# A change to a kernel

A Trainium2 kernel in raw Bass. Each change is traced through the code before it is run; then its result is given, and at the end why.

## The inputs

From the reference program:

~~~python
D_MODEL = 2048
BATCH = 1
SEQ = 256
DEPTH = 1
CHUNK = 64
N_MIXERS = 2
N_RWKV = (DEPTH + N_MIXERS - 1) // N_MIXERS
N_MAMBA = DEPTH // N_MIXERS
RWKV_HEAD = 64
RWKV_HEADS = D_MODEL // RWKV_HEAD
LORA_DECAY = 96
LORA_ICLR = 96
LORA_VALUE = 64
LORA_GATE = 256
GN_EPS = 64e-5
SSM_INNER = 2 * D_MODEL
SSM_HEAD = 64
SSM_HEADS = SSM_INNER // SSM_HEAD
SSM_GROUPS = 8
SSM_HPG = SSM_HEADS // SSM_GROUPS
SSM_STATE = 128
SSM_CONV = 4
SSM_BC = SSM_GROUPS * SSM_STATE
SSM_CONV_DIM = SSM_INNER + 2 * SSM_BC
SSM_PROJ = SSM_INNER + SSM_CONV_DIM + SSM_HEADS
FFN_HIDDEN = 5504
FFN_CONV = 3
RMS_EPS = 1e-6
N_MOD = 6
ATTN_WIDTH = D_MODEL // 2
HEAD_DIM = 64
N_Q_HEADS = ATTN_WIDTH // HEAD_DIM
N_KV_HEADS = 2
GROUP = N_Q_HEADS // N_KV_HEADS
KV_WIDTH = N_KV_HEADS * HEAD_DIM
WINDOW = 128
BLOCK = 128
RNN_WIDTH = D_MODEL - ATTN_WIDTH
RNN_HEAD_DIM = 128
N_RNN_HEADS = RNN_WIDTH // RNN_HEAD_DIM
MIX_WIDTH = ATTN_WIDTH + RNN_WIDTH
D_FF = 4 * D_MODEL
EPS = 1e-6
def setup_inputs(seed=0):
    out = dict(first_inputs(seed))
    for name, value in second_inputs(seed + 1).items():
        if name != "x":
            out[name + "_2"] = value
    return out
def setup_inputs(seed=0):
    import zlib
    import numpy as np
    out = dict(_drawn_inputs(seed))
    spreads = {}
    factors = {'rwkv_w1': 3.418,
     'rwkv_w2': 3.391,
     'rwkv_a0': 2.79,
     'rwkv_ln_b': 8.0,
     'ffn_conv_b': 8.0,
     'rnn_lb_logits_2': 8.0,
     'rnn_norm_gain_2': 2.827,
     'attn_sinks_2': 2.728,
     'attn_out_gain_2': 3.177}
    for name, (base, spread) in spreads.items():
        noise = np.random.default_rng([zlib.crc32(name.encode()), seed]).standard_normal(out[name].shape)
        drawn = base * np.exp(spread * noise) if base else spread * noise
        out[name] = jnp.asarray(drawn.astype(out[name].dtype))
    for name, factor in factors.items():
        out[name] = (out[name] * factor).astype(out[name].dtype)
    return out
~~~

## The kernel

This version passes the check below. Parts that the changes do not touch are left out, as marked.

~~~python
from contextlib import ExitStack
import numpy as np
import concourse.bass as bass
from concourse import mybir
ALU = mybir.AluOpType
ACT = mybir.ActivationFunctionType
AX = mybir.AxisListType.X
F32 = mybir.dt.float32
FR = mybir.dt.float32r
U32 = mybir.dt.uint32
P = 128
T = 256
D = 2048
ND = D // P
# ... lines 15 to 38 left out
CST_FIELDS = [("ident", 128), ("ones", 128), ("blk", 128), ("gmask", 128), ("lmask", 384), ("istack", 64),
              ("slopes", 16), ("eps", 1), ("eps_head", 1)]
# ... lines 41 to 48 left out
class Tally(dict):
    def up(self, name, by=1):
        self[name] = self.get(name, 0) + by
# ... lines 52 to 76 left out
def two_blocks(nc, A):
    ctx = ExitStack()
    with ctx:
        def sem(name):
            return ctx.enter_context(nc.semaphore("s_" + name))
        def sb(stack, name, shape, dt=F32):
            return stack.enter_context(nc.sbuf_tensor(name, shape, dt))
# ... lines 84 to 94 left out
        def plan_gemm(W, segments, k_tiles):
            groups = []
            for segs in segments:
                width = sum(n for _, n in segs) * P
# ... lines 99 to 119 left out
        g_r, g_k, g_v = (plan_gemm(wr[0, i], quads, list(range(ND))) for i in range(3))
        g_o = plan_gemm(wo_, quads, list(range(ND)))
        thirds = [(0, 15), (15, 29), (29, 43)]
        g_f = []
        for a, b in thirds:
            segs = [[(i, min(2, b - i)), (NF + i, min(2, b - i))] for i in range(a, b, 2)]
            f1 = plan_gemm(A["ffn_w_in"][0], segs, list(range(ND)))
            g_f.append((f1, plan_gemm(A["ffn_w_out"][0], quads, list(range(a, b)))))
# ... lines 128 to 143 left out
        g_m = []
        for q in range(4):
            segs = [[(i, 4)] for i in range(16 * q, 16 * q + 16, 4)]
            f1 = plan_gemm(A["w_up_2"][0], segs, list(range(ND)))
            g_m.append((f1, plan_gemm(A["w_down_2"][0], quads, list(range(16 * q, 16 * q + 16)))))
# ... lines 149 to 151 left out
        stream[30:30] = flat(g_r)[1:2]
        stream[28:28] = flat(g_r)[0:1]
        rest = [x for piece in range(4, 12) for x in plan_ada(piece)]
        for n, c in enumerate(flat(g_r) + flat(g_k) + flat(g_v)):
            stream += [c] * (n > 1) + ([rest.pop(0)] if n % 16 in (3, 5, 7, 9, 11) or n == 45 else [])
        end_r = len(stream)
        stream += [rest.pop(0) for _ in range(24)]
# ... lines 159 to 161 left out
        for f1, f2 in g_f:
            stream += flat(f1)
# ... lines 164 to 169 left out
        for f1, f2 in g_m:
            stream += flat(f1) + flat(f2)
        end_m = len(stream)
        place = {c["number"]: i for i, c in enumerate(stream) if c["kind"] == "w"}
        gemms = [g_r, g_k, g_v, g_o] + [x for p in g_f for x in p] + [g_p, g_o2] + [x for p in g_m for x in p]
# ... lines 175 to 182 left out
        s_sq, s_sp, s_sqmm, s_rt, s_rst = sem("sq"), sem("sp"), sem("sqmm"), sem("rt"), sem("rst")
# ... lines 184 to 209 left out
        halves_of = [f"L{n}_{i}" for n in range(8) for i in range(2)]
# ... lines 211 to 214 left out
                   + "L6_0 L6_1 L7_0 L7_1 sq0 sq1 sq2 sq3 rt".split())
        gV = Steps(sem("gV"), "lb0 lb2 lb3 lbr lb4 lb5 ff ky fq e1 d0 d1 q1 k1".split()
                   + [x for n in range(MASKED) for x in (f"L{n}_0", f"L{n}_1", f"e{n + 2}", f"q{n + 2}", f"k{n + 2}")]
                   + "q7 k7 og0 og1 og2 og3 rs rc fin0 fin1 fin2 fin3".split())
        hP = Steps(sem("hP"), "sc tr av".split())
        hA = Steps(sem("hA"), "ex pr pt".split())
        hV = Steps(sem("hV"), "ss mx nm dn rc".split())
        tile_bank, tile_before, in_bank = [], [], {}
        by_age, done = [], Tally()
        for gm in gemms:
            if gm in (g_r, g_o, g_f[0][0], g_o2):
                by_age = list(range(7))
            if gm is g_p:
                by_age, bank6_read = [2, 3, 4, 5, 0, 1], in_bank[6]
                gm.sem, name = s_ps, "ps"
            elif gm in [f1 for f1, _ in g_f]:
                gm.sem, name = s_cv, "cv"
            elif gm in [f1 for f1, _ in g_m]:
                gm.sem, name = s_um, "um"
            elif gm in [f2 for _, f2 in g_f + g_m]:
                gm.sem, name = s_acc, "acc"
            else:
                gm.sem, name = s_ev, "ev"
            n = gm.tile_end - gm.tile0
            gm.at = done.up(name, n) - n
            for i in range(gm.tile0, gm.tile_end, 2):
                b = next(b for b in by_age if b < {g_p: 6, g_r: 5}.get(gm, 7))
                by_age.remove(b)
                by_age.append(b)
                tile_bank += [b, b]
                tile_before += [in_bank.get(b), None]
                in_bank[b] = gm.read_out(i + 2 - gm.tile0)
        def ada_half_no(number, k):
            return number + 1 if number < EARLY else EARLY + 2 * (number - EARLY) + k + 1
        def ada_cols(piece):
            return T + 8 * piece if 8 < piece < 10 else 0
        def ada_done(number):
            return ada_half_no(number, 1)
        chunk_done, n_used = {}, 0
        for gm in gemms:
            for g, chunks in enumerate(gm.groups):
                for ch in chunks:
                    if ch is chunks[-1]:
                        chunk_done[ch["number"]] = (s_tile, gm.base[g] + ch["width"] // P)
                    else:
                        n_used += 1
                        chunk_done[ch["number"]] = (s_used, n_used)
        X = sb(ctx, "X", [P, ND, T])
# ... lines 263 to 268 stand in the diff
        GB = sb(ctx, "GB", [P, 16])
        OMKA = GB
        RST = sb(ctx, "RST", [P, T])
        MX = sb(ctx, "MX", [P, 4, T])
        XX = sb(ctx, "XX", [P, 4, T])
        R = sb(ctx, "R", [P, ND, T])
        pair_wt = ctx.enter_context(nc.psum_tensor("ps01", [P, 2, 512], F32))
        pair_q = ctx.enter_context(nc.psum_tensor("ps23", [P, 2, 512], F32))
        banks = [pair_wt[:, 0, :], pair_wt[:, 1, :], pair_q[:, 0, :], pair_q[:, 1, :]]
        pair_yu = ctx.enter_context(nc.psum_tensor("ps45", [P, 2, 512], F32))
        banks += [pair_yu[:, 0, :], pair_yu[:, 1, :]]
        banks += [ctx.enter_context(nc.psum_tensor(f"ps{i}", [P, 512], F32)) for i in range(6, 8)]
        RAW, ACC, WH, WL = {}, {}, {}, {}
        def raw_ring(stack, tag):
            RAW[tag] = sb(stack, f"RAW{tag}", [P, DEPTH[tag], 2048])
            if tag in "asb":
                ACC[tag] = sb(stack, f"ACC{tag}", [P, 1 if tag == "b" else 2, 1024])
        def weight_rings(stack, tag):
            WH[tag] = sb(stack, f"WH{tag}", [P, WN, 2048], FR)
            WL[tag] = sb(stack, f"WL{tag}", [P, WN, 2048], FR)
        st_a = ExitStack()
        HV = sb(st_a, "HV", [P, ND, T + 1])
        TH = sb(st_a, "TH", [96, T])
        AL = sb(st_a, "AL", [96, T])
        SG = sb(st_a, "SG", [P, 2, T])
        K = sb(st_a, "K", [P, ND, T])
        W2 = sb(st_a, "W2", [96, 256])
        A2 = sb(st_a, "A2", [96, 256])
        st_raw = ExitStack()
        raw_ring(st_raw, "a")
        st_r = ExitStack()
        XA = sb(st_r, "XA", [P, ND, 2 * T], FR)
        sb(st_r, "step_a", [P, 16])
        weight_rings(st_r, "a")
        st_r.close()
        st_raw.close()
        st_s = ExitStack()
        M64 = XX[:, 2, :]
        sig, cum, pm, pp, a_, kk, kp = [sb(st_s, f"b{i}", [P, 512]) for i in range(7)]
        BK = sb(st_s, "BK", [P, 8, 128])
        TS = sb(st_s, "TS", [P, 8, 64])
        WS = sb(st_s, "WS", [P, 8, 64])
        QSS = [sb(st_s, f"QS{q}", [P, 8, 64]) for q in range(2)]
        ST = sb(st_s, "ST", [P, 2, 64])
        CEN = XX[:, 3, 0:P]
        STT = XX[:, 3, P:2 * P].rearrange("p (i n) -> p i n", i=2)
        SD = sb(st_s, "SD", [P, 2, 128])
# ... lines 316 to 372 left out
        def cst(name):
            at, size = COFF[name]
            return C[:, at:at + size]
        ident, ones, blk = cst("ident"), cst("ones"), cst("blk")
        lmask, istack, gmask = cst("lmask"), cst("istack"), cst("gmask")
# ... lines 378 to 398 left out
        def bank_of(gm, g, t):
            return banks[tile_bank[gm.base[g] + t]]
# ... lines 401 to 487 left out
        for r in range(-1, 10):
            for kind, name in ROUND:
                b = r + 1 if kind == "a" else r - 2
                if kind == "p" and r in PIECE_AT:
                    side_bank[kind, r, name] = banks[6 + len(read_by) % 2]
                    side_before[kind, r, name] = read_by[len(read_by) - 2]
                    read_by.append((s_mod, PIECE_AT[r] + 1))
                elif kind != "p" and 0 <= b < 8:
                    u = len(read_by)
                    key = (kind, b, name)
                    side_bank[key] = banks[6 + u % 2]
# ... lines 499 to 505 left out
        Y_BANK, U_BANK = banks[4], banks[5]
# ... lines 507 to 539 left out
        def end_of(n, half):
            e = ends[n].rearrange("p (b i) -> p b i", i=2)
            return e[:, :, half:half + 1]
# ... lines 543 to 550 left out
        o_banks = [banks[b][:, :] for b in range(7) if b not in first_banks][:3]
        b_banks = o_banks + [banks[7][:, :]]
        f_uses = []
        for (a, a_end), (f1, f2) in zip(thirds, g_f):
            for g, chunks in enumerate(f1.groups):
                i0 = a + 2 * g
                f_uses.append((i0, min(2, a_end - i0)))
        ring_of = [("a", 0, end_r, None), ("s", end_r, end_s, (s_bar, 4)), ("b", end_s, end_p, (s_bar, 8)),
                   ("d", end_p, end_m, (s_tile, g_p.tile_end))]
        def tag_of(i):
            return next(tag for tag, lo, hi, _ in ring_of if lo <= i < hi)
        def acc_of(tag, piece):
            return ACC[tag][:, 0 if tag == "b" else piece % 2, :]
        slot_of, landed, seen = [], [], [0] * RAWN
        for tag, lo, hi, _ in ring_of:
            for i in range(lo, hi):
                slot = (i - lo) % DEPTH[tag]
                slot_of.append(slot)
                seen[slot] += 16 * len(stream[i]["parts"])
                landed.append((s_raw[slot], seen[slot]))
        def sync_program(sp):
            for tag, lo, hi, free in ring_of:
                if free and tag != "b":
                    sp.wait_ge(*free)
                for i in range(lo, hi):
                    if tag == "b" and i == lo:
                        sp.wait_ge(s_ada, ada_done(8 * 8 + 7))
                        sp.wait_ge(*aP(7, "bv"))
                        sp.wait_ge(*aA(7, "uv1"))
                        sp.wait_ge(*aV(7, "bo"))
                        sp.wait_ge(*aG(7, "zu"))
                    if tag == "b" and i == lo + 1:
                        sp.wait_ge(*tA(7, "q5"))
                    if tag == "b" and i == lo + 2:
                        sp.wait_ge(*free)
                    if i >= lo + DEPTH[tag]:
                        old = stream[i - DEPTH[tag]]
                        if old["kind"] == "ada":
                            sp.wait_ge(s_ada, ada_done(old["number"]))
                            if old["number"] < EARLY:
                                sp.wait_ge(s_adp, old["number"] + 1)
                        else:
                            sp.wait_ge(s_wl, old["number"] + 1)
                    for dst, src in stream[i]["parts"]:
                        sp.dma_start(dst(RAW[tag], slot_of[i]), src).then_inc(s_raw[slot_of[i]], 16)
            for q in range(4):
                sp.wait_ge(s_xn, 3 * ND + 4 * q + 4)
                sp.dma_start(A["out"][:, 4 * q:4 * q + 4, :], X[:, 4 * q:4 * q + 4, :]).then_inc(s_out, 16)
            sp.wait_ge(s_out, 64)
        def tensor_program(pe):
            tally = Tally()
# ... lines 602 to 607 stand in the diff
            def early_half(i):
                item = stream[i]
                piece, kc = item["piece"], item["kc"]
                if kc == 0 and piece == 1:
                    take7()
                if kc == 0 and piece > 1:
                    pe.wait_ge(s_rowc, piece - 1)
                pe.wait_ge(*landed[i])
                for m in range(2):
                    mm = pe.matmul(banks[ROW_BANKS[piece % 2][m]][0:1, :], SC[:, 2 * kc + 1:2 * kc + 2],
                                   RAW["a"][:, slot_of[i], 1024 + m * 512:1536 + m * 512], start=(kc == 0), stop=False,
                                   skip_group_check=True)
                mm.then_inc(s_adp, 1)
            def early_rows(piece):
                pe.wait_ge(s_ada, ada_done(8 * piece + 7))
                for m in range(2):
                    mm = pe.matmul(banks[ROW_BANKS[piece % 2][m]][0:1, :], ones[:, 0:1],
                                   acc_of("a", piece)[:, m * 512:m * 512 + 512], start=False, stop=True,
                                   skip_group_check=True)
                mm.then_inc(s_row, 1)
            def early_column(piece):
                pe.wait_ge(s_rowc, piece + 1)
                if piece == 2:
                    pe.wait_ge(s_mod, 1)
                for m in range(8):
                    mm = pe.matmul(banks[ADA_BANK[piece]][:, m:m + 1], acc_of("a", piece)[0:1, m * P:(m + 1) * P],
                                   ones[0:1, 0:1], start=True, stop=True)
                mm.then_inc(s_adamm, 1)
                if piece == 3:
                    last7[0] = (s_mod, 4)
            def low_rank(j):
                for which, lw, outs in ((0, LW1, [(5, 0, 0, 96)]), (1, LA1, [(5, T, 0, 96)]),
                                        (2, LG1, [(6, 0, 0, P), (6, T, P, P)])):
                    n = 3 * j + which
                    pe.wait_ge(s_mix, 4 * j + which + 1)
                    for b, z, o, m in outs:
                        mm = pe.matmul(banks[b][0:m, z:z + T], lw[:, j, o:o + m], R[:, n % 4, :],
                                       start=(j == 0 and z == 0), stop=(j == ND - 1), skip_group_check=True)
                    mm.then_inc(s_lora, 1)
            def walk_to(end):
                while at[0] < end:
                    item, tag = stream[at[0]], tag_of(at[0])
                    at[0] += 1
                    if item["kind"] == "ada" and item["number"] < EARLY:
                        early_half(at[0] - 1)
                    elif item["kind"] == "ada" and item["kc"] == 7:
                        piece = item["piece"]
                        pe.wait_ge(s_ada, ada_done(item["number"]))
                        z = ada_cols(piece)
                        if not z:
                            take7()
                        for m in range(8):
# ... lines 660 to 665 stand in the diff
                            last7[0] = (s_mod, piece + 1)
            def walk(number):
                walk_to(place[number] + 1)
            def stat(stage, j, n):
                if j == 0:
                    take7()
                if column7:
                    pe.wait_ge(*column7.pop())
                if j < n_pair[stage]:
                    pe.wait_ge(s_sp, pair_at_[stage] + j // 2 + 1)
                else:
                    pe.wait_ge(s_sq, sq_at[stage] + j + 1)
                pe.matmul(banks[7][:, 0:T], ones, XX[:, (xx_at[stage] + j) % 4, :], start=(j == 0),
                          stop=(j >= n - 2 if j < n_pair[stage] else j == n - 1),
                          skip_group_check=True).then_inc(s_sqmm, 1)
                if square_done(stage, j)[1] == sum_end[stage]:
                    last7[0] = (s_rt, rms_no[stage] + 1)
            def rms(stage, n, first=0):
                for j in range(first, n):
# ... lines 685 to 696 stand in the diff
                    for ci, ch in enumerate(chunks):
                        walk_to(place[ch["number"]])
                        tag = tag_of(place[ch["number"]])
                        w, width = ch["number"] % WN, ch["width"]
                        pe.wait_ge(s_wl, ch["number"] + 1)
                        def high(kk_, k, t, half):
                            i = gm.base[g] + t
                            first = half == 0 and k == 0 and t % 2 == 0
# ... lines 705 to 711 stand in the diff
                                pe.matmul(banks[tile_bank[i]][:, z + cut:z + T], WH[tag][:, w, o:o + P],
                                          acts(k)[:, x + cut:x + T], start=first, stop=False, skip_group_check=True)
                        def low(kk_, k, t):
                            i = gm.base[g] + t
                            o, z = kk_ * width + t * P, t % 2 * T
                            last = k == chunks[-1]["ks"][-1]
                            mm = pe.matmul(banks[tile_bank[i]][:, z:z + T], WL[tag][:, w, o:o + P], acts(k)[:, 0:T],
                                           start=False, stop=last, skip_group_check=True)
                            if last:
                                mm.then_inc(s_tile, 1)
                            return mm
                        full = len(ch["ks"]) == 4
                        if g and ch is chunks[-1]:
                            for t0 in range(0, nt, 2):
                                for half in range(2):
                                    for kk_, k in enumerate(ch["ks"]):
                                        for t in range(t0, t0 + 2):
                                            high(kk_, k, t, half)
                                for kk_, k in enumerate(ch["ks"]):
                                    for t in range(t0, t0 + 2):
                                        mm = low(kk_, k, t)
                                if hook and t0 == 0 and full:
                                    hook(g, ci, 0)
                        else:
                            for kk_, k in enumerate(ch["ks"]):
                                if g == 0:
                                    if stage and k % 2:
                                        stat(stage, k - 1, ND)
                                    pe.wait_ge(*ready(k))
                                for half in range(2):
                                    for t in range(nt):
                                        high(kk_, k, t, half)
                                for t in range(nt):
                                    mm = low(kk_, k, t)
                                if hook and kk_ == 1 and full:
                                    hook(g, ci, 0)
                        if ch is not chunks[-1]:
                            mm.then_inc(s_used, 1)
                        if hook:
                            hook(g, ci, 1)
            def take(kind, b, name):
                before = side_before[kind, b, name]
                if before:
                    pe.wait_ge(*before)
                return side_bank[kind, b, name]
            def side(r):
                b = r + 1 if r < 7 else None
# ... lines 759 to 782 left out
                if r in PIECE_AT:
# ... lines 784 to 786 left out
                    for m in range(8):
                        mm = pe.matmul(bank[:, m:m + 1], ACC["s"][:, piece % 2, m * P:(m + 1) * P], ones[:, 0:1],
# ... lines 789 to 922 left out
            def heads():
                for n in range(66):
                    h = n // 4
                    tile, hp, g, sl = h // 2, h % 2, h // 8, h % 2
                    if n % 4 == 0 and h < 16:
# ... lines 928 to 934 left out
                        pe.matmul(banks[6][:, 0:128], PJ[:, tile, 0:P], KD[:, g, hp, 0:P], start=True, stop=True)
                        pe.matmul(banks[6][:, 128:384], PJ[:, tile, P:2 * P], KD[:, g, hp, :], start=True,
                                  stop=True).then_inc(hP.sem, 1)
                    if n % 4 == 3:
                        pe.wait_ge(*hA(h, "pr"))
                        for m in range(3):
                            mm = pe.transpose(banks[6][:, m * P:(m + 1) * P], SS[:, sl, m * P:(m + 1) * P], ident)
                        mm.then_inc(hP.sem, 1)
                    if n % 4 == 1 and h:
# ... lines 944 to 949 left out
                        bo = banks[7]
# ... lines 951 to 955 left out
            def beside_p():
                slots = heads()
                def hook(g, ci, half):
                    if g == 1 and ci == 3 and half:
                        take7()
                        pe.wait_ge(s_ps, 2)
                        for n in range(2):
                            mm = pe.transpose(banks[7][:, n * P:(n + 1) * P], PJ[:, 9, n * P:(n + 1) * P], ident)
# ... lines 964 to 966 left out
                    if g == 10 and (ci, half) in AT_STATS:
                        last7[0] = (s_at, 8)
                        for j in AT_STATS[ci, half]:
                            stat("at", j, 8)
                    if g == 10 and (ci, half) == (2, 1):
# ... lines 972 to 984 left out
            def hgrn():
# ... lines 986 to 990 left out
                def level(n):
# ... lines 992 to 998 left out
                    for i in range(2):
                        if n < 7:
                            bank = take(f"L{n}_{i}")
# ... lines 1002 to 1004 left out
                                mm = pe.matmul(bank[:, m * P:(m + 1) * P], keys[n % 2][:, g // 2, z],
                                               queries[n % 2][:, g // 2, z], start=True, stop=True)
                        else:
                            for j in range(4 * i, 4 * i + 4):
                                mm = pe.matmul(bank[:, j * P:(j + 1) * P], keys[1][:, j, 0:P],
                                               queries[1][:, j, P:2 * P], start=True, stop=True)
                        mm.then_inc(gP.sem, 1)
                level(0)
                for i in range(2):
                    bank = take(f"it{i}")
                    for m in range(8):
                        g = 8 * i + m
                        mm = pe.transpose(bank[:, m * P:(m + 1) * P], IR[:, g // 2, (g % 2) * P:(g % 2) * P + P],
                                          ident)
                    mm.then_inc(gP.sem, 1)
                for n in range(1, 8):
                    level(n)
                take7()
                pe.wait_ge(*gV(0, f"L{MASKED - 1}_1"))
                pe.wait_ge(*gA(0, "L7_1"))
                for step in range(5):
                    if step < 4:
                        bank = o_banks[step % 3]
                        if step == 3:
                            pe.wait_ge(*gV(0, "og0"))
                        for i in range(2):
                            j, z = 2 * step + i, i * T
                            pe.matmul(bank[:, z:z + P], IT[:, 2 * j, :], AM[:, 2 * j, :], start=True, stop=True)
                            pe.matmul(bank[:, z + P:z + 2 * P], IT[:, 2 * j, :], AU[:, j, :], start=True, stop=False)
                            mm = pe.matmul(bank[:, z + P:z + 2 * P], IT[:, 2 * j + 1, :], AM[:, 2 * j + 1, :],
                                           start=False, stop=True)
                        mm.then_inc(gP.sem, 1)
                    if step:
                        pe.wait_ge(*gA(0, f"sq{step - 1}"))
                        for m in range(4):
                            o = 4 * step - 4 + m
                            mm = pe.matmul(banks[7][:, o:o + 1], SQ[:, P * o:P * o + P], ones[:, 0:1], start=True,
                                           stop=True)
                        mm.then_inc(gP.sem, 1)
            def beside_o2():
                behind = stat_behind("o2")
                def hook(g, ci, half):
                    if g == 0 and ci == 0 and not half:
                        pe.wait_ge(*gV(0, "rc"))
                        for step in range(4):
                            for m in range(4):
                                o = 4 * step + m
# ... lines 1052 to 1057 stand in the diff
                    behind(g, ci, half)
                return hook
            pe.wait_ge(s_first, 32)
            pe.wait_ge(s_sc, 1)
            walk_to(3)
            for j in range(ND):
                stat("x", j, ND)
                if j % 4 == 3:
                    walk_to(4 + j // 4)
            walk_to(9)
            early_rows(0)
            walk_to(11)
            early_column(0)
            walk_to(16)
            early_rows(1)
            walk_to(17)
            early_column(1)
            pe.wait_ge(s_l1, 48)
            for j in range(8):
                walk_to(WINDOW[j])
                if j == 7:
                    early_rows(3)
                low_rank(j)
                if j == 3:
                    early_rows(2)
                if j == 4:
                    early_column(2)
            early_column(3)
            pe.wait_ge(s_mod, 3)
            def beside_r(g, ci, half):
# ... lines 1088 to 1093 stand in the diff
                gemm(gm, xa, lambda k, which=which: (s_xl, split_at[which] + k + 1), g_v.end,
                     hook=beside_r if gm is g_r else None)
            walk_to(end_r)
            barrier(pe, tally)
            pe.wait_ge(s_m64, 16)
            weave(side(-1))
            for r in range(10):
                weave(stage_t(r) if r < 8 else None, stage_s(r - 1) if 0 < r < 9 else None, side(r))
            at[0] = end_s
# ... lines 1103 to 1110 stand in the diff
                gemm(f2, fa, lambda k, done=done: (s_fl, done + k + 1), lim,
                     hook=stat_behind("f2") if f2 is g_f[-1][1] else None)
# ... lines 1113 to 1123 stand in the diff
                gemm(f2, fb, lambda k, done=done: (s_fl, done + k + 1), lim,
                     hook=stat_behind("m2") if final else None)
                done += 16
            rms("m2", ND, 12)
        def scalar_program(act):
            tally = Tally()
            at = [0]
            def walk(number):
                while at[0] <= place[number]:
                    i = at[0]
                    item = stream[i]
                    at[0] += 1
                    if item["kind"] == "w":
                        n, size, tag = item["number"], item["size"], tag_of(i)
                        act.wait_ge(*landed[i])
                        if n >= WN:
                            act.wait_ge(*chunk_done[n - WN])
                        act.activation(WH[tag][:, n % WN, 0:size], RAW[tag][:, slot_of[i], 0:size],
                                       ACT.Copy).then_inc(s_wh, 1)
            def square(stage, j, src):
                u = xx_at[stage] + j
                if u >= 4:
                    act.wait_ge(*xx_done[u - 4])
                act.activation(XX[:, u % 4, :], src, ACT.Square).then_inc(s_sq, 1)
            def root(stage):
                act.wait_ge(s_sqmm, sum_end[stage])
                act.activation(rst(stage), banks[7][:, 0:T], ACT.Sqrt, scale=1.0 / (P * n_sq[stage]),
                               bias=cst("eps")).then_inc(s_rt, 1)
            def rms(stage, tiles, ready):
                for j, src in enumerate(tiles):
                    act.wait_ge(*ready(j))
                    square(stage, j, src)
                root(stage)
            def squared(stage, gm, j, n_pg):
                act.wait_ge(*gm.read_out(j + 1))
                square(stage, j, R[:, j, :])
                act.wait_ge(s_pg, n_pg)
# ... lines 1161 to 1166 stand in the diff
            def square_of(stage, gm, j):
                act.wait_ge(*gm.read_out(j + 1))
                square(stage, j, R[:, j, :])
            def residual(stage, gm, first):
                for j in range(first, ND):
                    square_of(stage, gm, j)
                root(stage)
                for j in range(12, ND):
                    act.activation(R[:, j, :], R[:, j, :], ACT.Copy, scale=GB[:, j:j + 1]).then_inc(s_rs, 1)
            def raw_norm(stage, behind, dst, gain, first):
                for j in range(ND):
                    if j in (5, 9):
                        walk(first + j // 4 + 1)
                    act.wait_ge(s_xn, xn_at[behind] + j // 2 * 2 + 2)
                    act.activation(dst(j)[:, 0:T], X[:, j, :], ACT.Copy, scale=vec(gain, j, 1)).then_inc(s_xh, 1)
                    square(stage, j, X[:, j, :])
            def gemm(gm, limit, evac, hook=None, evac_first=()):
                for g, chunks in enumerate(gm.groups):
                    for ci, ch in enumerate(chunks):
                        walk(min(ch["number"] + 2, limit - 1))
                        last = ch is chunks[-1]
                        if last and g in evac_first:
                            evac(gm, g)
                        if hook:
                            hook(g, ci, ch)
                        if last and g not in evac_first:
                            evac(gm, g)
            def evac_to(dst, stage=None):
                def evac(gm, g):
                    for t in range(0, n_tiles(gm, g), 2):
                        act.wait_ge(s_tile, gm.base[g] + t + 2)
                        act.activation(dst(gm, g, t), b2(bank_of(gm, g, t)), ACT.Copy).then_inc(s_ev, 2)
                        if stage and g == 3 and t == 0:
                            square_of(stage, gm, 12)
                            square_of(stage, gm, 13)
                return evac
            def no_evac(gm, g):
                pass
            def xa_hi(which, j):
                act.wait_ge(s_mix, mix_no(which, j))
                act.activation(XA[:, j, 0:T], mix_of(which, j), ACT.Copy).then_inc(s_xh, 1)
            def mix_hook(which):
                def hook(g, ci, ch):
                    if which == "k" and g == 1 and ci == 0:
                        act.wait_ge(s_lora, 3 * ND)
                        act.activation(TH[:, :], banks[5][0:96, 0:T], ACT.Tanh)
                        act.activation(SG[:, 0, :], banks[6][:, 0:T], ACT.Sigmoid)
                        act.activation(SG[:, 1, :], banks[6][:, T:2 * T], ACT.Sigmoid)
                        act.activation(AL[:, :], banks[5][0:96, T:2 * T], ACT.Copy).then_inc(s_lo, 1)
# ... lines 1216 to 1231 left out
            def side(r):
# ... lines 1233 to 1274 left out
                if e is not None:
                    act.wait_ge(*zP(e, "v"))
                    act.activation(Y2, e_bank(e, "v")[:, :], ACT.Ln, scale=1.0 / 64, bias=cst("eps_head")).then_inc(
# ... lines 1278 to 1322 left out
            def heads():
                for n in range(66):
# ... lines 1325 to 1335 left out
                    if n % 4 == 1:
# ... lines 1337 to 1342 left out
                        if h and h % 2 == 0:
                            act.wait_ge(*hP(h - 1, "av"))
                            act.activation(PJ[:, h // 2 - 1, :], banks[7][:, 0:T], ACT.Copy).then_inc(s_at, 1)
                    if n % 4 == 3:
# ... lines 1347 to 1349 left out
                        act.activation(PT[:, sl, :], banks[6][:, 0:384], ACT.Copy).then_inc(hA.sem, 1)
# ... lines 1351 to 1355 left out
            def beside_p():
                slots = heads()
                def hook(g, ci, ch):
# ... lines 1359 to 1363 left out
                    if g == 1 and ci == 3:
                        act.wait_ge(s_vtp, 1)
                        act.activation(VT, banks[7][:, 0:256].rearrange("p (n m) -> p n m", n=2),
# ... lines 1367 to 1390 left out
            def hgrn():
# ... lines 1392 to 1458 left out
                act.activation(HN[:, :], HN[:, :], ACT.Sqrt).then_inc(gA.sem, 1)
# ... lines 1460 to 1463 left out
            act.dma_start(C[:, :], A["csts"]).then_inc(s_first, 16)
# ... lines 1465 to 1473 left out
            def row_copy(piece):
                act.wait_ge(s_row, piece + 1)
                for m in range(2):
                    a = act.activation(acc_of("a", piece)[0:1, m * 512:m * 512 + 512],
                                       banks[ROW_BANKS[piece % 2][m]][0:1, :], ACT.Copy)
# ... lines 1479 to 1501 left out
            gemm(g_r, g_v.end, evac_to(to_r), mix_hook("k"), evac_first=(3,))
            gemm(g_k, g_v.end, evac_to(to_k), mix_hook("v"), evac_first=(3,))
            gemm(g_v, g_v.end, evac_to(to_v))
            barrier(act, tally)
            weave(side(-1))
            def first_weights():
                for _ in range(8):
# ... lines 1509 to 1511 left out
                for _ in range(3):
# ... lines 1513 to 1527 left out
            prenorm("f", xb, lambda j: GA[:, j:j + 1], lambda j: MOD[:, 48 + j:48 + j + 1], g_f[0][0].first)
            n_ut, n_val, group, f2_end = 0, 0, 0, None
            act.wait_ge(s_utz, 1)
            for f1, f2 in g_f:
                for g, chunks in enumerate(f1.groups):
# ... lines 1533 to 1536 left out
                    for t in range(0, 2 * nt, 2):
                        u = (n_ut + t) % 4
                        act.wait_ge(s_tile, f1.base[g] + t + 2)
                        if n_ut + t >= 4:
                            act.wait_ge(s_cv2, n_ut + t - 2)
                        act.activation(UT[:, u:u + 2, 2:T + 2], b2(bank_of(f1, g, t)), ACT.Copy)
                    if n_val:
                        act.wait_ge(s_fl, n_val)
                    for t in range(2 * nt):
                        u, z = (n_ut + t) % 4, t % 2 * T
                        tile = i0 + t if t < nt else NF + i0 + t - nt
                        act.activation(CVR[:, u, :], bank_of(f1, g, t)[:, z:z + T], ACT.Identity,
# ... lines 1549 to 1564 left out
                gemm(f2, lim, no_evac,
                     squared_behind("f2", f2, 2) if f2 is g_f[-1][1] else None)
            residual("f2", g_f[-1][1], 12)
# ... lines 1568 to 1573 left out
            lim = g_m[-1][1].end
            gemm(g_o2, lim, evac_to(to_r, "o2"), squared_behind("o2", g_o2, 3))
            residual("o2", g_o2, 14)
            raw_norm("m", "o2", xd, "mlp_pre_gain_2", g_m[0][0].first)
            n_um, f2_end = 0, None
            for f1, f2 in g_m:
                for g, chunks in enumerate(f1.groups):
# ... lines 1581 to 1592 left out
                gemm(f2, lim, no_evac,
                     squared_behind("m2", f2, 4) if f2 is g_m[-1][1] else None)
            residual("m2", g_m[-1][1], 12)
        def vector_program(dve):
# ... lines 1597 to 1599 left out
            def ada_finish(now=None):
                while unread and (now is None or unread[0][1] + 3 <= now):
# ... lines 1602 to 1604 left out
                    dve.tensor_tensor(MOD[:, o:o + 8], banks[ADA_BANK[piece]][:, ada_cols(piece):ada_cols(piece) + 8],
# ... lines 1606 to 1709 left out
            def first_gain(half):
                z = slice(8 * half, 8 * half + 8)
                dve.wait_ge(s_mod, 2 * half + 2)
                dve.tensor_scalar(GA[:, z], MOD[:, 16 + 8 * half:24 + 8 * half], 1.0, None, ALU.add).then_inc(s_ga, 1)
                dve.wait_ge(s_ga, half + 1)
                dve.tensor_tensor(GA[:, z], GA[:, z], vec("norm_mix_pre", 8 * half, 8), ALU.mult).then_inc(s_gb, 1)
# ... lines 1716 to 1911 left out
            def heads():
                for n in range(66):
# ... lines 1914 to 1916 left out
                    if n % 4 == 0 and h < 16:
                        slope = cst("slopes")[:, h:h + 1]
# ... lines 1919 to 1923 left out
                        dve.scalar_tensor_tensor(out=SS[:, sl, 0:128], in0=DIST[:, 128:256], scalar=slope,
                                                 in1=banks[6][:, 0:128], op0=ALU.mult, op1=ALU.add)
                        dve.scalar_tensor_tensor(out=SS[:, sl, 128:384], in0=DIST, scalar=slope,
                                                 in1=banks[6][:, 128:384], op0=ALU.mult,
# ... lines 1928 to 2042 left out
            def hgrn():
                def masked(n):
                    h = 2 ** n
                    mk = MK[:, 64 * n:64 * n + 64].rearrange("p (g b t) -> p g b t", g=1, t=h)
                    for i in range(2):
                        dve.wait_ge(*gP(0, f"L{n}_{i}"))
                        dve.wait_ge(*gV(0, f"L{n - 1}_{i}" if n else f"d{i}"))
                        dve.copy_predicated(am_part(i, h), mk.to_broadcast([P, 8, 64 // h, h]),
                                            l_part(f"L{n}_{i}", h)).then_inc(gV.sem, 1)
# ... lines 2052 to 2076 left out
                dve.tensor_scalar(HN[:, :], banks[7][:, 0:16], 1.0 / 128, 1e-6, ALU.mult, ALU.add).then_inc(gV.sem, 1)
# ... lines 2078 to 2110 left out
            gemm(g_r, g_v.end, no_evac, mix_hook("k"))
            gemm(g_k, g_v.end, no_evac, mix_hook("v"))
            gemm(g_v, g_v.end, no_evac)
# ... lines 2114 to 2117 left out
            def first_weights():
                for _ in range(8):
                    yield
                for _ in range(3):
# ... lines 2122 to 2142 left out
            prenorm("f", xb, g_f[0][0].first)
            n_ut, n_val, group = 0, 0, 0
            for f1, f2 in g_f:
                for g, chunks in enumerate(f1.groups):
# ... lines 2147 to 2173 left out
                if f2 is g_f[-1][1]:
# ... lines 2175 to 2177 left out
                gemm(f2, lim, first_sum if f2 is g_f[0][1] else accumulate)
# ... lines 2179 to 2186 left out
            lim = g_m[-1][1].end
            gates(vec("mix_post_gain_2"))
            gemm(g_o2, lim, no_evac)
            residual("o2", raw_lo("m", xd, "mlp_pre_gain_2"), g_m[0][0].first)
            n_um = 0
            for f1, f2 in g_m:
                for g, chunks in enumerate(f1.groups):
# ... lines 2194 to 2199 left out
                    for t in range(0, 4, 2):
                        dve.wait_ge(s_tile, f1.base[g] + t + 2)
                        dve.tensor_tensor(UM[:, t:t + 2, :], b2(bank_of(f1, g, t)),
# ... lines 2203 to 2214 left out
                if f2 is g_m[-1][1]:
                    gates(vec("mlp_post_gain_2"))
                gemm(f2, lim, first_sum if f2 is g_m[0][1] else accumulate)
# ... lines 2218 to 2293 left out
        block = ctx.enter_context(nc.Block())
# ... lines 2295 to 2299 left out
def constants():
# ... lines 2301 to 2309 left out
    put("ones", 1.0)
    put("eps", 1e-6)
# ... lines 2312 to 2325 left out
    m64 = np.ones((P, T + P), f)
# ... lines 2327 to 2354 left out
def kernel(**inputs):
# ... lines 2356 to 2359 left out
    A = {n: nc.dram_tensor(f"in_{n}", a.shape, mybir.dt.from_np(a.dtype), kind="ExternalInput").ap()
         for n, a in arrays.items()}
    A["out"] = nc.dram_tensor("out_x", (P, ND, T), F32, kind="ExternalOutput").ap()
# ... lines 2363 to 2366 left out
~~~

## The check

Each version is built for the chip and then run in the instruction-level simulator with its race detector on. The run must end, and the outputs must be finite and agree with the reference within bounds. A version can fail by a data race, a semaphore race, a deadlock, NaN or inf, wrong values, a read of memory that it has not written, or a refusal by the build. The simulator fills memory that was never written with NaN and refuses most reads of bytes that still belong to an earlier tile.

## Change 1, to the kernel above

~~~diff
--- before.py
+++ after.py
@@ -263,6 +263,7 @@
         V = sb(ctx, "V", [P, NVEC])
         C = sb(ctx, "C", [P, NCST])
         MOD = sb(ctx, "MOD", [P, 96])
+        ROOT = sb(ctx, "ROOT", [P, 1])
         BT = sb(ctx, "BT", [P, 96])
         SC = sb(ctx, "SC", [P, 16])
         GA = sb(ctx, "GA", [P, 16])
@@ -602,6 +603,7 @@
             at = [0]
             last7 = [None]
             column7 = []
+            small = [False]
             def take7():
                 if last7[0] is not None:
                     pe.wait_ge(*last7[0])
@@ -660,6 +662,7 @@
                             mm = pe.matmul(banks[7][:, z + m:z + m + 1], acc_of(tag, piece)[:, m * P:(m + 1) * P],
                                            ones[:, 0:1], start=not z, stop=True, skip_group_check=True)
                         mm.then_inc(s_adamm, 1)
+                        small[0] = True
                         if z:
                             column7.append((s_mod, piece + 1))
                         else:
@@ -685,12 +688,21 @@
                     stat(stage, j, n)
             def stat_behind(stage):
                 def hook(g, ci, half):
-                    late = 4 * g - 4 + ci - 2 if stage == "f2" else 4 * g - 5 + ci
+                    late = 4 * g - 4 + ci - 2 if stage in ("o", "f2") else 4 * g - 5 + ci
                     if g and half and late >= 0 and late % 2 == 0:
                         stat(stage, late, ND)
                 return hook
-            cut_at = {g_r: 128, g_k: 192, g_v: 64, g_f[0][0]: 128, g_f[1][0]: 64, g_f[2][0]: 192, g_m[0][0]: 128,
-                      g_m[1][0]: 32, g_m[2][0]: 224, g_m[3][0]: 160}
+            parted = [g_r, g_k, g_v] + [f1 for f1, _ in g_f + g_m]
+            def first_part(gm, ci, kk_, t, half):
+                if half or t:
+                    return T
+                if kk_ == 1 and small[0]:
+                    small[0] = False
+                    return 128
+                return 64 if gm in parted and (ci, kk_) == (2, 0) else T
+            def warm(n):
+                for _ in range(n):
+                    pe.matmul(banks[7][:, 384:512], ones, C[:, 0:P], start=True, stop=True)
             def gemm(gm, acts, ready, limit, stage=None, hook=None):
                 for g, chunks in enumerate(gm.groups):
                     nt = n_tiles(gm, g)
@@ -705,7 +717,7 @@
                             if first and tile_before[i] is not None:
                                 pe.wait_ge(*tile_before[i])
                             o, z, x = kk_ * width + t * P, t % 2 * T, half * T
-                            cut = cut_at.get(gm, T) if (ci, kk_, t, half) == (2, 0, 0, 0) else T
+                            cut = first_part(gm, ci, kk_, t, half)
                             pe.matmul(banks[tile_bank[i]][:, z:z + cut], WH[tag][:, w, o:o + P],
                                       acts(k)[:, x:x + cut], start=first, stop=False, skip_group_check=True)
                             if cut < T:
@@ -1052,6 +1064,7 @@
                                 mm = pe.matmul(b_banks[step][:, m * P:(m + 1) * P], HN[:, o:o + 1].to_broadcast([P, P]),
                                                ident, start=True, stop=True)
                             mm.then_inc(gP.sem, 1)
+                        small[0] = True
                     if g == 0 and ci == 3 and half:
                         pe.wait_ge(*gV(0, "fin3"))
                         last7[0] = gV(0, "fin3")
@@ -1088,6 +1101,7 @@
                 if g == 0:
                     for j in LORA_BEHIND.get((ci, half), ()):
                         low_rank(j)
+                        small[0] = True
             for gm, which in ((g_r, "r"), (g_k, "k"), (g_v, "v")):
                 if gm is g_k:
                     pe.wait_ge(s_lo, 1)
@@ -1103,8 +1117,11 @@
             barrier(pe, tally)
             lim = g_p.end
             gemm(g_o, xb, lambda k: (s_xl, split_at["o"] + k + 1), lim, hook=stat_behind("o"))
+            stat("o", 10, ND)
             rms("o", ND, 12)
+            warm(16)
             rms("f", ND)
+            warm(14)
             done = 0
             for f1, f2 in g_f:
                 gemm(f1, xb, lambda k: (s_xl, split_at["f"] + k + 1), lim)
@@ -1113,11 +1130,13 @@
                 done += len([k for ch in f2.groups[0] for k in ch["ks"]])
             stat("f2", 10, ND)
             rms("f2", ND, 12)
+            warm(20)
             gemm(g_p, xb, lambda k: (s_xl, split_at["p"] + k + 1), lim, stage="p", hook=beside_p())
             hgrn()
             lim = g_m[-1][1].end
             gemm(g_o2, xd, lambda k: (s_xl, split_at["o2"] + k + 1), lim, hook=beside_o2())
             rms("o2", ND, 12)
+            warm(18)
             for f1, f2 in g_m:
                 first, final = f1 is g_m[0][0], f2 is g_m[-1][1]
                 gemm(f1, xd, lambda k: (s_xl, split_at["m"] + k + 1), lim, stage="m" if first else None)
@@ -1161,6 +1180,8 @@
                 act.activation(R[:, j, :], R[:, j, :], ACT.Copy, scale=GB[:, j:j + 1]).then_inc(s_rs, 1)
             def squared_behind(stage, gm, n_pg):
                 def hook(g, ci, ch):
+                    if g == 2 and ci == 0 and stage in ("o", "f2"):
+                        act.activation(ROOT[:, :], cst("eps"), ACT.Sqrt)
                     if g:
                         squared(stage, gm, 4 * g - 4 + ci, n_pg)
                 return hook
~~~

### Trace

1. The diff, hunk by hunk.
- H1: new SBUF tensor `ROOT` [P, 1], 4 bytes per partition, in `ctx` ahead of `BT`.
- H2, H3, H6, H7: a Python flag `small`, set after an ada column, after the `b_banks` matmuls, and after `low_rank(j)`.
- H4: `stat_behind` gives stage "o" the "f2" formula. `cut_at` is replaced by `parted` and `first_part`. `warm(n)` writes `banks[7][:, 384:512]` from `ones` and `C[:, 0:P]`.
- H5: `high` takes `cut` from `first_part`.
- H8: `stat("o", 10, ND)`, `warm(16)`, `warm(14)`.
- H9: `warm(20)`, `warm(18)`.
- H10: a ScalarE Sqrt of `cst("eps")` into `ROOT`, for stages "o" and "f2".

2. Can a cut fall on a matmul with `first`, so that the second part repeats `start=True`? `first = half == 0 and k == 0 and t % 2 == 0`. The 128 cut needs `kk_ == 1`, and the 64 cut needs `ci == 2`. With `list(range(ND))`, k=0 is chunk 0, `kk_` 0, so neither cut meets it. For `list(range(a, b))` with a=15, k is never 0 at `kk_ == 1` either. Both parts carry `start=False` and cover `z:z+cut` and `z+cut:z+T`, each column once. The sums are unchanged.

3. `small` is read at trace time in program order and reset once used. It only chooses a cut, and no `then_inc` depends on it. The `s_tile` and `s_used` counts stay as they were.

4. Stage "o" statistics before the change. `late = 4g-5+ci`, even and non-negative, with g=1..3 and ci=0..3: g=1 gives 0, 2; g=2 gives 4, 6; g=3 gives 8, 10. Then `rms("o", ND, 12)` gives 12..15.
After the change, `late = 4g-6+ci`: g=1 gives 0 (ci=2); g=2 gives 2, 4; g=3 gives 6, 8. The added `stat("o", 10, ND)` supplies 10, then 12..15 follow. The sequence 0, 2, 4, 6, 8, 10, 12..15 is the same, so `s_sqmm` reaches the same values and `sum_end["o"]` holds.

5. Does the one-chunk delay deadlock? ScalarE's `square` for `u` waits on `xx_done[u - 4]`. Square j is issued at chunk (g, ci) with j = 4g-4+ci, after `walk(ch["number"] + 2)`.
- Square 4, at (2,0), needs the pair-0 stat, now at the end of (1,2), which is earlier.
- Square 6, at (2,2), needs stat 2 at the end of (2,0). TensorE's chunk (2,0) needs weights that ScalarE already copied at (1,2).
- Square 10, at (3,2), needs stat 6 at the end of (3,0). Square 12 needs stat 8 at the end of (3,2), and 14 needs stat 10, issued right after the gemm.
- Stat 10 waits on `s_sp` for squares 10 and 11, which need only stats up to 6.
The producer of `s_sp` is left out. No cycle appears in the printed waits.

6. `ROOT`: the input `cst("eps")` lies in `C`, loaded by `act.dma_start(C[:, :], ...)` and read as a bias since the first `root`. `ROOT` is never read. Its two writes are on ScalarE, one gemm in stage "o" and one in "f2", with many semaphore waits between them. The operand is SBUF fp32 [P, 1], which is legal. The growth in space is small.

7. `warm` operands: `ones` and `C[:, 0:P]` (the `ident` field) are fp32 in SBUF, and TensorE has waited `s_first` 32. The output is 128 fp32 columns inside one bank. Values are finite and never read by a printed line.

8. Written-bits. The Trainium skill, "PSUM — Partial Sum Buffer", states that a first matmul clears the bits of the whole bank but not the data. Each `warm` follows the last `stat` of its stage, so the sum in `0:T` is complete and stays readable. The next stage begins with `start=(j == 0)`. One open point: `ones[:, 0:1], start=not z` for pieces with z. `ada_cols` is non-zero only for piece 9: z = 256+72 = 328, columns 328..335, with `start=False`. These depend on clear bits left by an earlier start. `warm` sets bits only on 384..511 and its start clears the rest, so 328..335 still overwrite. These columns are also disjoint from the `warm` output.

9. Who else touches bank 7 while `warm(16)` runs? TensorE order: `stat("o", 15)` writes `banks[7][:, 0:T]` with `.then_inc(s_sqmm, 1)`, reaching `sum_end["o"]`, and only records `last7[0] = (s_rt, rms_no[stage] + 1)`. ScalarE's `root` does `act.wait_ge(s_sqmm, sum_end[stage])` and then reads `banks[7][:, 0:T]`, incrementing `s_rt`. `warm` contains no `take7()` and no wait. Its 16 matmuls sit directly behind that last stat, and the `root` read is released by the same event. Neither waits on the other. The first wait on `s_rt` is `take7()` in `stat("f", 0)`, after all 16.

10. Do disjoint columns close this? The read covers columns 0..255 and the write 384..511, both on all 128 partitions, so all four quadrants of bank 7. The Trainium skill, "PSUM — Partial Sum Buffer", states that a TensorE write and a ScalarE read on one bank and quadrant collide even at disjoint columns, that the reader mostly gets wrong data, and that the guard goes by bank and not by address. Each `warm` matmul also has `start=True`, which acts on the whole bank. The existing write at columns 328..335 skips `take7()` on entry. Its neighbours in the stream are partly left out, and `stat` guards its read through `column7.pop()`, so it gives no cover for `warm`. The pair is unordered on every schedule: a bank conflict.

11. The remaining calls have the same shape.
- `warm(14)` follows `stat("f", 15)`, against `root("f")`; the body of ScalarE's `prenorm` is left out.
- `warm(20)` follows `rms("f2", ND, 12)`, against `root` in `residual("f2", g_f[-1][1], 12)`.
- `warm(18)` follows `rms("o2", ND, 12)`, against `root` in `residual("o2", g_o2, 14)`.
Earlier users of columns 384..511, such as the side banks and `b_banks`, are closed by the barrier before `g_o` and by `last7[0] = gV(0, "fin3")` taken at `stat("o2", 0)`.

12. Weighing. The cuts, the moved statistics and `ROOT` close in steps 2 to 6, with no count changed. The one fault is the unguarded `warm` write into bank 7 beside ScalarE's `root` read, first met at `warm(16)` after stage "o" and repeated three times. The bytes do not overlap, so the outcome rests on the conflict being judged by bank. By the bank rule, the forecast is a data race in the form of a PSUM bank conflict.

Verdict before the run: it fails with a data race (chance of passing: 40 in 100).

### Result

The version failed with a data race.

~~~text
PsumBankConflict: PSUM bank conflict (core 0): Activation READ(ps7) and the earlier PE WRITE(ps7) both use PSUM bank 7, partitions 0-31, and nothing orders them: the earlier instruction is PE instruction #6407 and engine Activation is only synchronized with PE instructions through #6397.
Prior Instruction I-16036 :  PE Matmult out=[dt.float32@ps7_set+384:[[512, 128], [1, 128]]] in=[dt.float32@C_set:[[978, 128], [1, 128]], dt.float32@C_set+128:[[978, 128], [1, 128]]] start_tensor_calc=True stop_tensor_calc=True tile_size=(128, 128) tile_position=(0, 0) 
Current Instruction I-2212 : ACT Activation wait:S[s_sqmm]>=26 out=[dt.float32@RST_set:[[256, 128], [1, 256]]] in=[dt.float32@ps7_set:[[512, 128], [1, 256]], dt.float32@C_set+976:[[978, 128], [1, 1]], 0.00048828125, 0] func=ActivationFunctionType.Sqrt  update:S[s_rt]++1
~~~

## Trying a fix

Steps 9 and 10 found this fault. PE #6407 is a `warm(16)` matmul on `ps7` columns 384..511; the Activation is `root("o")`, waiting on `s_sqmm`>=26 (16 stage "x" plus 10 stage "o" sums). Its synchronization stops at PE #6397. `warm` needs the `s_rt` wait held in `last7`; step 11's calls share it.

~~~diff
--- before.py
+++ after.py
@@ -702,4 +702,5 @@
                 return 64 if gm in parted and (ci, kk_) == (2, 0) else T
             def warm(n):
+                take7()
                 for _ in range(n):
                     pe.matmul(banks[7][:, 384:512], ones, C[:, 0:P], start=True, stop=True)
~~~

Each `warm` follows the final stat of its stage, which leaves `last7` at `(s_rt, rms_no[stage] + 1)`, so `take7()` holds all four calls until ScalarE has read bank 7. `root` needs only sums already issued, so no cycle is added, and no count or space changes. `column7` was emptied by those stats. The remaining risk is a second fault in the moved stage "o" statistics or the unguarded `ROOT` write, where the left-out lines matter. Chance of passing: 85 in 100.

The patched version passed the check.

The run confirms the bank 7 order in the simulator (the patched version was not run on a chip). `take7()` cures the fault at all four calls and adds no more order than needed. It gives up the overlap of `warm` with the `root` read. That `last7` holds the `s_rt` wait at each call rests partly on the left-out `square_done` and `sum_end`; the run ended, so no cycle arose in it.

## Why change 1 failed

The deciding rule is in the message and in the Trainium skill, "PSUM — Partial Sum Buffer": two engines on one bank and quadrant must be ordered, even at disjoint columns.

Before the change, the next printed TensorE write to bank 7, `stat("f", 0)`, first waited on `s_rt` through `take7()`.

A chip would be harmed: by the same page, an overlap raises `PSUM_COLLISION` and mostly gives the reader wrong data (not run).

The trace in hindsight. Steps 9 and 10 decided it, and they hold.

The message settles the doubt of step 12: the conflict is judged by bank, not by bytes. It also confirms `warm(16)` after stage "o" as the first place. The patched version keeps the cuts, the moved statistics, `ROOT` and all four `warm` calls, and it passed, so no second fault showed in the simulator. That the three later calls conflicted as well, as step 11 has it, no run showed on its own.

Steps 2, 5, 8 and 11 rested partly on left-out lines: the `ks` of `plan_gemm`, `xx_done` and the producer of `s_sp`, the place of piece 9 in the stream, and `prenorm`.

To carry over. When a change adds matmuls into unused columns of a PSUM bank, find every ScalarE or VectorE access to that bank and quadrant, and check that each is ordered before or after the new matmuls. An access that the preceding TensorE increment releases is the first to look at. Disjoint columns do not order the two engines.
